# A change to a kernel

A Trainium2 kernel in raw Bass. Each change is traced through the code before it is run; then its result is given, and at the end why.

## The inputs

From the reference program:

~~~python
D_MODEL = 1024
BATCH = 1
SEQ = 512
DEPTH = 2
ATTN_HEADS = 8
HEAD_DIM = 64
ATTN_WIDTH = ATTN_HEADS * HEAD_DIM
DILATED_PATTERNS = ((128, 1), (512, 4), (2048, 16))
REL_BUCKETS = 32
REL_MAX_DISTANCE = 1024
SSD_HEADS = 16
SSD_HEADDIM = 64
SSD_INNER = SSD_HEADS * SSD_HEADDIM
SSD_GROUPS = 2
SSD_STATE = 128
SSD_XBC = SSD_INNER + 2 * SSD_GROUPS * SSD_STATE
SSD_CONV = 7
SSD_CHUNK = 128
SC_WIDTH = 512
SC_CONV = 3
MIX_WIDTH = ATTN_WIDTH + SSD_INNER + SC_WIDTH
N_IN = 3 * ATTN_WIDTH + SSD_INNER + SSD_XBC + 2 * SSD_HEADS + 3 * SC_WIDTH
D_FF = 2816
FFN_CONV = 3
EPS = 1e-6
NEG_INF = -1e30
kernel_name = "hybrid_dilated_ssd_shortconv_encoder"
_drawn_inputs = setup_inputs
def setup_inputs(seed: int = 0) -> dict:
    key = jax.random.key(seed)
    ks = jax.random.split(key, 24)
    nrm = lambda k, shape: jax.random.normal(k, shape, jnp.float32)
    dt0 = jnp.exp(jax.random.uniform(ks[8], (DEPTH, 2, SSD_HEADS), jnp.float32,
                                     math.log(1e-3), math.log(1e-1)))
    return {
        "x": nrm(ks[0], (BATCH, SEQ, D_MODEL)),
        "rel_table": 0.5 * nrm(ks[1], (REL_BUCKETS, ATTN_HEADS)),
        "norm1_g": 1.0 + 0.1 * nrm(ks[2], (DEPTH, D_MODEL)),
        "w_in": nrm(ks[3], (DEPTH, D_MODEL, N_IN)) * D_MODEL ** -0.5,
        "q_norm_g": 1.0 + 0.1 * nrm(ks[4], (DEPTH, HEAD_DIM)),
        "k_norm_g": 1.0 + 0.1 * nrm(ks[5], (DEPTH, HEAD_DIM)),
        "ssd_conv_w": nrm(ks[6], (DEPTH, SSD_CONV, SSD_XBC)) * SSD_CONV ** -0.5,
        "ssd_conv_b": 0.01 * nrm(ks[7], (DEPTH, SSD_XBC)),
        "ssd_dt_bias": dt0 + jnp.log(-jnp.expm1(-dt0)),
        "ssd_a_log": jnp.log(jax.random.uniform(ks[9], (DEPTH, 2, SSD_HEADS), jnp.float32, 1.0, 16.0)),
        "ssd_d": 1.0 + 0.1 * nrm(ks[10], (DEPTH, SSD_HEADS)),
        "ssd_norm_g": 1.0 + 0.1 * nrm(ks[11], (DEPTH, SSD_INNER)),
        "sc_conv_w": nrm(ks[12], (DEPTH, SC_CONV, SC_WIDTH)) * SC_CONV ** -0.5,
        "sc_conv_b": 0.01 * nrm(ks[13], (DEPTH, SC_WIDTH)),
        "w_out": nrm(ks[14], (DEPTH, MIX_WIDTH, D_MODEL)) * MIX_WIDTH ** -0.5,
        "norm2_g": 1.0 + 0.1 * nrm(ks[15], (DEPTH, D_MODEL)),
        "ffn_w_up": nrm(ks[16], (DEPTH, D_MODEL, 2 * D_FF)) * D_MODEL ** -0.5,
        "ffn_conv_w": nrm(ks[17], (DEPTH, FFN_CONV, 2 * D_FF)) * FFN_CONV ** -0.5,
        "ffn_conv_b": 0.01 * nrm(ks[18], (DEPTH, 2 * D_FF)),
        "ffn_w_down": nrm(ks[19], (DEPTH, D_FF, D_MODEL)) * D_FF ** -0.5,
    }
def setup_inputs(seed=0):
    import zlib
    import numpy as np
    out = dict(_drawn_inputs(seed))
    spreads = {}
    factors = {'q_norm_g': 6.744,
     'k_norm_g': 5.996,
     'ssd_conv_b': 3.958,
     'sc_conv_b': 8.0,
     'ffn_conv_b': 6.478}
    for name, (base, spread) in spreads.items():
        noise = np.random.default_rng([zlib.crc32(name.encode()), seed]).standard_normal(out[name].shape)
        drawn = base * np.exp(spread * noise) if base else spread * noise
        out[name] = __import__('jax').numpy.asarray(drawn.astype(out[name].dtype))
    for name, factor in factors.items():
        out[name] = (out[name] * factor).astype(out[name].dtype)
    return out
~~~

## The kernel

This version passes the check below. Parts that the changes do not touch are left out, as marked.

~~~python
import math
from contextlib import ExitStack
import numpy as np
import concourse.bass as bass
from concourse import mybir
F32, F32R = mybir.dt.float32, mybir.dt.float32r
ACT, ALU = mybir.ActivationFunctionType, mybir.AluOpType
P = 128
D_MODEL, SEQ, DEPTH = 1024, 512, 2
HEADS, HEAD_DIM = 8, 64
PATTERNS = ((128, 1), (512, 4), (2048, 16))
BUCKETS, MAX_DISTANCE = 32, 1024
SSD_HEADS, SSD_GROUPS = 16, 2
# ... lines 14 to 20 left out
DOWN_C = -(-FF_T // KT)
# ... lines 22 to 39 left out
XBC_ORDER = (8, 9, 10, 11, 0, 1, 2, 3, 4, 5, 6, 7)
CHUNKS = ([("qk", n) for n in range(8)] + [("dt", 0)] + [("v", j) for j in range(4)] + [("xbc", n) for n in XBC_ORDER]
# ... lines 42 to 44 left out
POS = {c: i for i, c in enumerate(CHUNKS)}
SLOTS = CHUNKS[POS["sc", 0]:POS["o2", 0]]
TILES = ([("qk", n) for n in range(8)] + [("dt", 0)] + [("xbc", n) for n in XBC_ORDER] + [("sc", j) for j in range(12)]
         + [("z", t) for t in range(8)] + [("o1", m) for m in range(8)] + [("o2", h) for h in range(16)] + [("up", j) for j in range(2 * FF_T)] + [("down", m) for m in range(KT)])
def _tile_banks():
    place, used, last = {}, {0: 0, 1: 0, 7: 0}, 1
    for kind, i in TILES:
        if kind in ("xbc", "o2", "up"):
            last = (1, 7, 0)[{"xbc": XBC_ORDER.index(i) if kind == "xbc" else 0, "o2": i, "up": i + 1}[kind] % 3]
        else:
            last = 1 - last % 7
        place[kind, i] = last, used[last]
        used[last] += 1
    return place, used
TILE_BANK, BANK_USES = _tile_banks()
XBC_BANK7 = sum(TILE_BANK["xbc", n][0] == 7 for n in XBC_ORDER)
# ... lines 61 to 66 left out
GROUP_AT = (2, 13)
SEG_AT = {GROUP_AT[h // 8] + h % 8 + (1 if h % 8 < 3 else 2): h for h in range(SSD_HEADS)}
WEIGH_AT = {GROUP_AT[h // 8] + 2 + h % 8: h for h in range(SSD_HEADS)}
PAIR_AT = {GROUP_AT[t // 4] + 4 + 2 * (t % 4): t for t in range(SSD_HEADS // 2)}
# ... lines 71 to 73 left out
        self.handle, self.per, self.now = handle, per, now
    def at(self, k):
        return self.handle, self.now[0] * self.per + k
class Steps:
    def __init__(self, eng, sem):
        self.eng, self.sem, self.n = eng, sem, 0
# ... lines 80 to 83 left out
def build_trunk(nc, a):
# ... lines 85 to 90 left out
        for n, at, shape, dt in parts:
# ... lines 92 to 98 left out
    def sem(name, per=0):
        return Count(ctx.enter_context(nc.semaphore(name)), per, now)
# ... lines 101 to 127 left out
    rm = region("region_m", 107,
# ... lines 129 to 138 left out
                ("e", 74, [P, 2, 2, SEQ], F32), ("mh_sc", 82, [P, 4, SEQ], F32R), ("ml_sc", 90, [P, 4, SEQ], F32R),
# ... lines 140 to 147 left out
    Q, K, XC, BC, V, QKSQ = (rm[n] for n in ("q_raw", "k_raw", "xc", "bc", "v", "qk_sq"))
    PTS, S, PR, BIAS = (rm[n] for n in ("probs_t", "scores", "probs", "bias_t"))
    QHI, QLO, KHI, KLO = (rm[n] for n in ("q_high", "q_low", "k_high", "k_low"))
    XT, SIN, BT, ER, EA, E = (rm[n] for n in ("x_tok", "s_in", "b_tok", "exp_rows", "exp_cs", "e"))
    HEAD_E = (E[:, 0, :, :], E[:, 1, :, :], rm["e_third"][:, :, :], SQ[:, :, :])
    SCC, CX, SCA, SCP, Z = (rm[n] for n in ("sc_c", "sc_cx", "sc_acc", "sc_prod", "z"))
    FHI, FLO, FG, FV, FS, FP = (rm[n] for n in ("ff_hi", "ff_lo", "ff_gate", "ff_val", "ff_silu", "ff_prod"))
    def mixed(part, k):
        if k < 8:
            return rm[f"m{part}_{('at', 'sc')[k // 4]}"][:, k % 4, :]
        return (rh[f"m{part}_ssd0"] if k < 12 else rm[f"m{part}_ssd1"])[:, k % 4, :]
# ... lines 159 to 161 left out
    def bank(i):
        return BANK[:, i, :]
# ... lines 164 to 175 left out
    bias_stored = sem("bias_stored")
    bias_landed = [sem(f"bias_landed{i}", 32) for i in range(4)]
    w_landed = [sem("w_landed0"), sem("w_landed1")]
    w_hi, w_lo, w_used = sem("w_hi", NCH), sem("w_lo", NCH), sem("w_used", NCH)
    evac = {b: sem(f"evac{b}", BANK_USES[b]) for b in BANK_USES}
    dve_step = sem("dve_step")
    sq_done, sq_added, ss_done = sem("sq_done", 16), sem("sq_added", 14), sem("ss_done", 4)
    ln_done, root_done, square_done = sem("ln_done", 4), sem("root_done", 4), sem("square_done", 1)
    n_hi, n_lo = sem("n_hi", 16), sem("n_lo", 16)
    y_sq, y_tree, y_hi, y_lo = sem("y_sq", 8), sem("y_tree", 4), sem("y_hi", 8), sem("y_lo", 8)
    x_part, x_added, o2_first = sem("x_part", 8), sem("x_added", 8), sem("o2_first", 8)
    qk_sq, qk_ss, qk_ln, qk_root, qk_norm = (sem(n, 8) for n in ("qk_sq_done", "qk_ss", "qk_ln", "qk_root", "qk_norm"))
    qk_high, qk_low = sem("qk_high", 8), sem("qk_low", 8)
    dt_row, r_col = sem("dt_row", 1), sem("r_col", 1)
    xbc_scaled, up_scaled, sca_scaled = sem("xbc_scaled", 12), sem("up_scaled", 2 * FF_T), sem("sca_scaled", 4)
    v_copied = sem("v_copied", 4)
    tap_first, tap_done, silu_done = sem("tap_first", 12), sem("tap_done", 12 * 5), sem("silu_done", 3)
    cx_tap, sca_done, sc_hi, sc_lo = sem("cx_tap", 4), sem("sca_done", 8), sem("sc_hi_done", 4), sem("sc_lo_done", 4)
    at_qk, at_neg, at_exp, at_p = (sem(n, UNITS) for n in ("at_qk", "at_neg", "at_exp", "at_p"))
    at_tr, at_ptc = sem("at_tr", UNITS), sem("at_ptc", UNITS)
    at_pv, at_hi, at_lo = sem("at_pv", UNITS), sem("at_hi", 4), sem("at_lo", 4)
    dt_tr, dt_x, dt_e, dt_w, dt_ln, a_exp, dt_done, lndt_done, da_done = (
        sem(n, 1) for n in ("dt_tr", "dt_x", "dt_e", "dt_w", "dt_ln", "a_exp", "dt_done", "lndt_done", "da_done"))
    cs_mm, cs_row, cs_exp, cs_tr, cs_col, dec_mm, dec_exp, ws_done = (
        sem(n, 1) for n in ("cs_mm", "cs_row", "cs_exp", "cs_tr", "cs_col", "dec_mm", "dec_exp", "ws_done"))
    tok_tr, tok_copied = sem("tok_tr", 10), sem("tok_copied", 10)
    cb_mm, cb_done, xs_done, st_mm, sin_done = sem("cb_mm", 2), sem("cb_done", 4), sem("xs_done", 12), sem("st_mm", 12), sem("sin_done", 12)
    seg_done, e_done, g_done, gs_done, y_mm = (
        sem(n, SSD_HEADS) for n in ("seg_done", "e_done", "g_done", "gs_done", "y_mm"))
    yo_mm, y_read, t_read, z_copied, y_comb = (sem(n, 8) for n in ("yo_mm", "y_read", "t_read", "z_copied", "y_comb"))
    z_done = sem("z_done", 2)
    ff_tap, ff_silu, ff_hi, ff_lo = sem("ff_tap", 2 * FF_T), sem("ff_silu_done", FF_T), sem("ff_hi_done", FF_T), sem("ff_lo_done", FF_T)
    def head_e(h):
        return HEAD_E[h % 4]
    def par(col, n=1):
        return PAR[:, now[0], col:col + n]
    def column(d, h):
        return d * DIR + h
    def direction_chunk(j):
        d, i = j % 2, j // 2
        return d, (i if d == 0 else QT - 1 - i)
    block = ctx.enter_context(nc.Block())
    @block.sync
    def _(sp):
        x_rows = a["x_t"].rearrange("(k p) s -> p k s", p=P)
        par_rows = a["params"].rearrange("l p n -> p l n")
        def load_x(i):
            sp.dma_start(X[:, 2 * i:2 * i + 2, :], x_rows[:, 2 * i:2 * i + 2, :]).then_inc(x_landed[i].handle, 16)
        sp.dma_start(PAR[:, :, 0:PA_CONV7], par_rows[:, :, 0:PA_CONV7]).then_inc(gains_landed.handle, 16)
        load_x(0)
        def bias(h):
            rows = bass.AP(scratch.tensor, h * COPIES * REL + P - 1, [[REL - 8, P // 8], [REL - 1, 8], [1, TOEP]])
            sp.dma_start(BIAS[:, h % 4, :], rows)\
# ... lines 229 to 239 left out
        def head_rows(h):
            grp, n = h // 8, h % 8
            if h == 0:
                sp.wait_ge(*rows_stored.at(32))
                sp.wait_ge(*at_pv.at(UNITS))
            if n % 4 == 3:
                sp.wait_ge(*st_mm.at(6 * grp + 6))
            if h >= 4:
                sp.wait_ge(*y_mm.at(2 * ((h - 4) // 2) + 2))
            rows = bass.AP(sum_rows.tensor, h * SEQ, [[0, P], [DIR * SEQ, 2], [1, SEQ]])
            sp.dma_start(head_e(h), rows).then_inc(rows_landed[h % 4].handle, 16)
        def pair_exps(t):
            if t >= 2:
                sp.wait_ge(*y_read.at(t - 1))
            for d in range(2):
                rows = bass.AP(sum_rows.tensor, (2 * DIR + DIR * d + 2 * t) * SEQ + (P, 0)[d], [[SEQ, 2], [0, 64], [1, SEQ - P]])
                sp.dma_start(EA[:, t % 2, d, :], rows).then_inc(ea_landed[t % 2].handle, 16)
        for layer in range(DEPTH):
            now[0] = layer
            for pos, (kind, i) in enumerate(CHUNKS):
                if kind == "dt":
                    g = layer * NCH + pos
                    sp.wait_ge(w_lo.handle, g - 1)
                    sp.dma_start(W[:, g % 2, 0:512].rearrange("p (a n) -> p a n", a=2),
                                 a["w_dt"][2 * layer:2 * layer + 2, :, :].rearrange("a p n -> p a n"))\
                        .then_inc(w_landed[g % 2].handle, 16)
                elif kind in ("o1", "o2"):
                    load(pos, a["w_out"], layer * 2 * KT + OUT_ORDER.index((i, int(kind[1]) - 1)))
                elif kind == "up":
                    load(pos, a["w_up"], layer * 2 * FF_T + i)
                elif kind == "dn":
                    last = i % DOWN_C == DOWN_C - 1
                    load(pos, a["w_down"], layer * DOWN_C * KT + i, (FF_T - (DOWN_C - 1) * KT) * P if last else CHUNK)
                else:
                    first = {"qk": C_QK, "v": C_V, "xbc": C_XBC, "z": C_Z, "sc": C_SC}[kind]
                    load(pos, a["w_in"], layer * C_DT + first + i)
# ... lines 276 to 283 stand in the diff
                    for piece in range(1, 4):
                        load_x(piece)
                    sp.dma_start(CON[:, :, :], a["constants"]).then_inc(con_landed.handle, 16)
                if layer == 0 and (kind, i) == ("qk", 1):
                    sp.dma_start(rm["onehot"][:, :], a["onehot"]).then_inc(setup_landed.handle, 16)
                    sp.dma_start(rm["log_count"][:, :], a["log_count"]).then_inc(setup_landed.handle, 16)
                    sp.dma_start(rm["table"][:, :], a["rel_table"]).then_inc(setup_landed.handle, 16)
                    sp.dma_start(PAR[:, :, PA_CONV7:PA_N], par_rows[:, :, PA_CONV7:PA_N]).then_inc(par_landed.handle, 16)
                if (kind, i) == ("v", 2):
                    if layer == 0:
                        sp.wait_ge(bias_stored.handle, 16)
                    sp.wait_ge(*w_used.at(1))
                    for h in range(4):
                        bias(h)
                for h in range(4, HEADS):
                    if kind == "xbc" and XBC_ORDER.index(i) == 2 + BLOCKS_BEFORE[4 * (h // 2 - 1) - 2] // KT:
                        sp.wait_ge(*at_neg.at(8 * (h // 2 - 1)))
                        bias(h)
        out_rows = a["out_t"].rearrange("(k p) s -> p k s", p=P)
        for m in range(KT):
            b, k = TILE_BANK["down", m]
            sp.wait_ge(*evac[b].at(k + 1))
            sp.dma_start(out_rows[:, m, :], X[:, m, :]).then_inc(x_stored.handle, 16)
        sp.wait_ge(x_stored.handle, 16 * KT)
    @block.gpsimd
    def _(pool):
# ... lines 310 to 324 left out
        def scale_states(n):
# ... lines 326 to 330 left out
            if j >= 2:
                pool.wait_ge(*st_mm.at(n - 1))
            g.tensor_tensor(SQ[:, j % 2, :].rearrange("p (h e) -> p h e", e=64), XT[:, c, :].rearrange("p (h e) -> p h e", e=64),
                            WS[:, c, col:col + 8].unsqueeze(2).to_broadcast([P, 8, 64]), ALU.mult).then_inc(xs_done.handle, 1)
# ... lines 335 to 340 left out
        def gate(t):
            pool.wait_ge(*t_read.at(t + 1))
            pool.wait_ge(*z_done.at(t // 4 + 1))
            g.tensor_tensor(XC[:, t, :], XC[:, t, :], Z[:, t % 4, :], ALU.mult).then_inc(y_comb.handle, 1)
        w_low(0)
        w_low(1)
        for layer in range(DEPTH):
            now[0] = layer
            for pos in range(POS["sc", 0]):
                low_after(*CHUNKS[pos])
                if layer == 0 and CHUNKS[pos] == ("qk", 2):
                    pool.wait_ge(bias_row.handle, 2)
                    g.dma_start(scratch[:, :, :], rm["bias_row"][:, :].unsqueeze(1).to_broadcast([HEADS, COPIES, REL]))\
                        .then_inc(bias_stored.handle, 16)
            for s, (kind, i) in enumerate(SLOTS):
                if kind == "sc" and i % 3 == 2:
                    t = i // 3
                    pool.wait_ge(*sc_hi.at(t + 1))
                    g.tensor_tensor(rm["ml_sc"][:, t, :], SCP[:, :], rm["mh_sc"][:, t, :].bitcast(F32), ALU.subtract)\
                        .then_inc(sc_lo.handle, 1)
                for grp in range(SSD_GROUPS):
                    if 0 <= s - GROUP_AT[grp] < 3:
                        for j in range(2):
                            scale_states(6 * grp + 2 * (s - GROUP_AT[grp]) + j)
                if s in WEIGH_AT:
# ... lines 366 to 374 stand in the diff
                    gate(7)
                if s == 23:
                    sum_squares(0)
            sum_squares(1)
            for m in range(KT):
                low_after("o2", m)
            for j in range(2 * FF_T):
                low_after("up", j)
                if j % 2 == 1:
                    t = j // 2
                    pool.wait_ge(*ff_hi.at(t + 1))
                    g.tensor_tensor(FLO[:, t, :], FP[:, :], FHI[:, t, :].bitcast(F32), ALU.subtract).then_inc(ff_lo.handle, 1)
            for i in range(DOWN_C * KT):
                low_after("dn", i)
    @block.scalar
    def _(act):
        sc = nc.scalar
        def w_high(n):
            act.wait_ge(w_landed[n % 2].handle, 16 * (n // 2 + 1))
            sc.activation(WHI[:, n % 2, :], W[:, n % 2, :], ACT.Copy).then_inc(w_hi.handle, 1)
        def high_after(kind, i):
            act.wait_ge(*w_used.at(POS[kind, i] + 1))
            n = now[0] * NCH + POS[kind, i] + 2
            if n < DEPTH * NCH:
                w_high(n)
        def norm_high(norm, k):
            sc.activation(HHI[:, k, :], X[:, k, :], ACT.Copy, scale=par((PA_N1, PA_N2)[norm] + k)).then_inc(n_hi.handle, 1)
# ... lines 402 to 407 left out
        def root(name, src, mean_scale):
            n = NORMS.index(name)
            act.wait_ge(*ss_done.at(n + 1))
            dst = (RSTD, RSTD2, rm["rstd_ssd1"][:, :], RSTD)[n]
# ... lines 412 to 419 left out
        def scan_high(t):
            act.wait_ge(*y_comb.at(t + 1))
            sc.activation(mixed("h", 8 + t), XC[:, t, :], ACT.Copy, scale=par(PA_SNG + t)).then_inc(y_hi.handle, 1)
        def qk_root_of(n):
            act.wait_ge(*qk_ss.at(n + 1))
            sc.activation(QKSQ[:, n, :], bank(6 + n % 2), ACT.Ln, bias=EPSC[:, 1 - n // 4:2 - n // 4],
                          scale=1.0 if n < 4 else 1.0 / HEAD_DIM).then_inc(qk_ln.handle, 1)
            act.wait_ge(*qk_ln.at(n + 1))
            sc.activation(QKSQ[:, n, :], QKSQ[:, n, :], ACT.Exp, scale=-0.5).then_inc(qk_root.handle, 1)
        def split_high(n):
            act.wait_ge(*qk_norm.at(n + 1))
            sc.activation((QHI, KHI)[n // 4][:, n % 4, :], (Q, K)[n // 4][:, n % 4, :], ACT.Copy).then_inc(qk_high.handle, 1)
        def centre_tap(i):
            n = XBC_ORDER[i]
            b, _ = TILE_BANK["xbc", n]
            col = PA_CONV7 + 8 * n
            act.wait_ge(*xbc_scaled.at(i + 1))
            sc.activation(conv_tile(n), bank(b), ACT.Identity, bias=par(col + 7), scale=par(col + 3)).then_inc(tap_first.handle, 1)
        def at_soft(u):
            act.wait_ge(*at_neg.at(u + 1))
            if u >= 4:
                act.wait_ge(*at_tr.at(u - 3))
            sc.activation(PR[:, u % 4, :], S[:, u % 2, :], ACT.Exp, bias=NEGMAX[:, u % 4:u % 4 + 1], scale=-1.0,
                          accum_out=DEN[:, u % 4:u % 4 + 1]).then_inc(at_exp.handle, 1)
        def at_evac(u):
            act.wait_ge(*at_tr.at(u + 1))
            if u >= 4:
                act.wait_ge(*at_pv.at(u - u % 2 - 2))
            sc.activation(PTS[:, u % 4, :, :], bank(4 + u % 2).rearrange("p (j i) -> p j i", i=P), ACT.Copy).then_inc(at_ptc.handle, 1)
        def at_out(t):
            act.wait_ge(*at_pv.at(8 * t + 8))
            sc.activation(rm["mh_at"][:, t, :], bank(6), ACT.Copy).then_inc(at_hi.handle, 1)
        act.wait_ge(eps_done.handle, 2)
        for layer in range(DEPTH):
            now[0] = layer
            sc.preload_act_table_set("natural_log_exp_and_others")
            if layer == 0:
                act.wait_ge(gains_landed.handle, 16)
                for k in range(KT):
                    act.wait_ge(x_landed[k // 2].handle, 16)
                    norm_high(0, k)
                    if k == 1:
                        w_high(0)
                for k in range(KT):
                    first_square(k)
                    if k == 3:
                        w_high(1)
            root("norm1", bank(6), 1.0 / D_MODEL)
            for n in range(8):
                b, k = TILE_BANK["qk", n]
                high_after("qk", n)
                act.wait_ge(*evac[b].at(k + 1))
                sc.activation(QKSQ[:, n, :], (Q, K)[n // 4][:, n % 4, :], ACT.Square).then_inc(qk_sq.handle, 1)
                if n >= 1:
                    qk_root_of(n - 1)
                if n >= 3:
                    split_high(n - 3)
            high_after("dt", 0)
            qk_root_of(7)
            split_high(5)
            high_after("v", 0)
            split_high(6)
            split_high(7)
            high_after("v", 1)
# ... lines 484 to 487 left out
            sc.activation(RCOL[:, :], bank(6).rearrange("p (c n) -> p c n", n=P)[:, :, 64], ACT.Copy).then_inc(r_col.handle, 1)
            act.wait_ge(*dt_w.at(1))
            sc.activation(SM[:, 3, :], SM[:, 2, :], ACT.Ln).then_inc(dt_ln.handle, 1)
            high_after("v", 2)
            act.wait_ge(*dt_done.at(1))
            sc.activation(SM[:, 2, :], SM[:, 2, :], ACT.Ln).then_inc(lndt_done.handle, 1)
            high_after("v", 3)
            act.wait_ge(*r_col.at(1))
            for c in range(QT):
                sc.activation(V[:, c, :], bank(2 + c), ACT.Copy, scale=RCOL[:, c:c + 1]).then_inc(v_copied.handle, 1)
            at_soft(0)
            at_soft(1)
            high_after("xbc", XBC_ORDER[0])
            centre_tap(0)
            for p in range(PAIRS):
                if p:
                    at_evac(2 * p - 2)
                    at_evac(2 * p - 1)
                for n in range(1, 12):
                    if LAST_PAIR[n] == p - 1:
                        centre_tap(n)
                if p + 1 < PAIRS:
                    at_soft(2 * p + 2)
                    at_soft(2 * p + 3)
                for n in range(1, 12):
                    if LAST_PAIR[n] == p:
                        high_after("xbc", XBC_ORDER[n])
                if p and p % 4 == 0:
                    at_out(p // 4 - 1)
            centre_tap(11)
            at_evac(UNITS - 2)
            at_evac(UNITS - 1)
            for s, (kind, i) in enumerate(SLOTS):
                if s in SEG_AT:
# ... lines 522 to 534 stand in the diff
                    sc.activation(T[0:64, 0, :], BANK[0:64, 2, :], ACT.Copy).then_inc(cs_row.handle, 1)
                    sc.activation(ER[0:64, :], BANK[0:64, 2, :], ACT.Exp).then_inc(cs_exp.handle, 1)
                    act.wait_ge(*dec_mm.at(1))
                    sc.activation(EW[:, :, :], bank(4).rearrange("p (c n) -> p c n", n=P), ACT.Exp).then_inc(dec_exp.handle, 1)
                    for b in (0, 1, 7):
                        last = max(k for (kd, _), (bk, k) in TILE_BANK.items() if kd == "xbc" and bk == b)
                        act.wait_ge(*evac[b].at(last + 1))
# ... lines 542 to 547 stand in the diff
                        act.wait_ge(*tok_tr.at(5 * grp + n + 1))
                        dst = BT[:, :, :].rearrange("p c n -> p (c n)") if n == 0 else XT[:, n - 1, :]
                        sc.activation(dst, bank((2, 4, 5, 6, 7)[n]), ACT.Copy).then_inc(tok_copied.handle, 1)
                if kind == "sc" and i % 3 == 1:
                    t = i // 3
                    b, n = TILE_BANK[kind, i]
                    act.wait_ge(*evac[b].at(n + 1))
                    if t:
                        act.wait_ge(*sc_hi.at(t))
                    sc.activation(SCA[:, :], CX[:, :], ACT.Identity, bias=par(PA_SC + 4 * t + 3), scale=par(PA_SC + 4 * t + 1))\
                        .then_inc(cx_tap.handle, 1)
                if 20 <= s < 24:
                    scan_square(s - 20)
                    scan_high(s - 20)
                if s == 25:
                    act.wait_ge(*y_read.at(8))
                    for t in range(4, 7):
                        scan_high(t)
                if s == 26:
                    scan_high(7)
                    root("ssd0", bank(6), 1.0 * SSD_GROUPS / SSD_W)
                    for t in range(4, 7):
                        scan_square(t)
            scan_square(7)
            for m in range(KT):
# ... lines 573 to 577 left out
                high_after("o2", m)
                if m == 0:
                    root("ssd1", bank(6), 1.0 * SSD_GROUPS / SSD_W)
# ... lines 581 to 589 left out
            for j in range(2 * FF_T):
                t, col = j // 2, PA_FF + 4 * j
                b, _ = TILE_BANK["up", j]
                high_after("up", j)
# ... lines 594 to 600 left out
                if j % 2 == 1:
                    b, n = TILE_BANK["up", j - 1]
                    act.wait_ge(*evac[b].at(n + 1))
                    if t:
                        act.wait_ge(*ff_hi.at(t))
                    sc.activation(FS[:, :], FG[:, t % 2, :], ACT.Silu).then_inc(ff_silu.handle, 1)
            for i in range(DOWN_C * KT):
                high_after("dn", i)
                if i % DOWN_C == DOWN_C - 1 and layer + 1 < DEPTH:
                    b, n = TILE_BANK["down", i // DOWN_C]
                    act.wait_ge(*evac[b].at(n + 1))
# ... lines 612 to 616 left out
    def _(dve):
# ... lines 618 to 621 left out
        def setup():
            for r in range(2):
                dve.wait_ge(bias_mm.handle, r + 1)
                v.tensor_tensor(rm["bias_row"][:, 512 * r:512 * r + 512], BANK[0:HEADS, 4 + r, :],
                                rm["log_count"][:, 512 * r:512 * r + 512], ALU.add).then_inc(bias_row.handle, 1)
# ... lines 627 to 652 left out
        def xbc_scale(i):
            b, _ = TILE_BANK["xbc", XBC_ORDER[i]]
            dve.wait_ge(*w_used.at(POS["xbc", XBC_ORDER[i]] + 1))
            v.tensor_tensor(bank(b), bank(b), RSTD, ALU.mult).then_inc(xbc_scaled.handle, 1)
        def tap(i, m):
            n = XBC_ORDER[i]
            b, _ = TILE_BANK["xbc", n]
# ... lines 660 to 669 left out
            if m == 5:
                ins.then_inc(evac[b].handle, 1)
            else:
                ins.then_inc(tap_done.handle, 1)
        def qk_scale(n):
            src = (Q, K)[n // 4][:, n % 4, :]
            dve.wait_ge(*qk_root.at(n + 1))
            dve.wait_ge(*evac[TILE_BANK["qk", n][0]].at(TILE_BANK["qk", n][1] + 1))
# ... lines 678 to 697 left out
        def at_low(t):
            dve.wait_ge(*at_hi.at(t + 1))
            v.tensor_tensor(rm["ml_at"][:, t, :], bank(6), rm["mh_at"][:, t, :].bitcast(F32), ALU.subtract).then_inc(at_lo.handle, 1)
# ... lines 701 to 706 left out
                    at = slice(P * c, P * c + P)
                    ins = v.tensor_scalar(head_e(h)[:, d, at], head_e(h)[:, d, at], AS[:, c, column(d, h):column(d, h) + 1], 80.0,
                                          ALU.subtract, ALU.min)
            ins.then_inc(seg_done.handle, 1)
        def weigh(h):
            dve.wait_ge(*e_done.at(h + 1))
            v.tensor_tensor(head_e(h), head_e(h), CB[:, :, :], ALU.mult).then_inc(g_done.handle, 1)
        def combine(t):
            dve.wait_ge(*y_mm.at(2 * t + 2))
            step(v.scalar_tensor_tensor(XC[:, t, :], XC[:, t, :], par(PA_D + t), bank(6 + t % 2), ALU.mult, ALU.add))
            dve.wait_ge(*yo_mm.at(t + 1))
            dve.wait_ge(*ea_landed[t % 2].at(32 * (t // 2 + 1)))
            spans = (slice(P, SEQ), slice(0, SEQ - P))
            if t:
                dve.wait_ge(*t_read.at(t))
            for d in range(2):
                step(v.tensor_tensor(T[:, d, spans[d]], BANK[:, 4 + d, spans[d]], EA[:, t % 2, d, :], ALU.mult))
            v.tensor_tensor(XC[:, t, spans[0]], XC[:, t, spans[0]], T[:, 0, spans[0]], ALU.add).then_inc(y_read.handle, 1)
        def mask_products(grp):
            dve.wait_ge(*cb_mm.at(grp + 1))
            for d in range(2):
                v.tensor_tensor(chunks(CB[:, d, :]), chunks(bank(6)), con[("le", "ge")[d]].unsqueeze(1).to_broadcast([P, QT, P]),
                                ALU.mult).then_inc(cb_done.handle, 1)
        def state_in(n):
# ... lines 731 to 738 stand in the diff
            dve.wait_ge(*sin_done.at(n - 1))
            step(v.tensor_tensor(T[:, d, :].rearrange("p (h e) -> p h e", e=64), SIN[:, d, i - 1, :].rearrange("p (h e) -> p h e", e=64),
                                 EW[:, c, col:col + 8].unsqueeze(2).to_broadcast([P, 8, 64]), ALU.mult))
            dve.wait_ge(*st_mm.at(n + 1))
            v.tensor_tensor(SIN[:, d, i, :], bank(4 + d), T[:, d, :], ALU.add).then_inc(sin_done.handle, 1)
        for layer in range(DEPTH):
            now[0] = layer
            if layer == 0:
                dve.wait_ge(gains_landed.handle, 16)
                for k in range(KT):
                    dve.wait_ge(x_landed[k // 2].handle, 16)
                    norm_low(0, k)
                for k in range(1, KT):
                    first_add(k)
            root_ready("norm1")
            for n in range(8):
                b, _ = TILE_BANK["qk", n]
                dve.wait_ge(*w_used.at(POS["qk", n] + 1))
                v.tensor_tensor((Q, K)[n // 4][:, n % 4, :], bank(b), RSTD, ALU.mult).then_inc(evac[b].handle, 1)
                if n == 0:
                    v.tensor_tensor(RSTD2, RSTD, RSTD, ALU.mult).then_inc(square_done.handle, 1)
                    v.tensor_copy(T[64:128, 0, :], RS[64:128, 0, :]).then_inc(dt_row.handle, 1)
                if n == 0 and layer == 0:
                    setup()
                if n >= 2:
                    qk_scale(n - 2)
                if n >= 4:
                    split_low(n - 4)
            b, _ = TILE_BANK["dt", 0]
            dve.wait_ge(*w_used.at(POS["dt", 0] + 1))
            v.tensor_tensor(T[0:64, 0, :], BANK[0:64, b, :], RS[0:64, 0, :], ALU.mult).then_inc(evac[b].handle, 1)
# ... lines 770 to 808 left out
                    at_neg_max(2 * p + 3)
                for n in range(12):
                    if n == 0 and p == 0 or n and LAST_PAIR[n] == p - 1:
                        for m in range(6):
                            tap(n, m)
                for n in range(1, 12):
                    if LAST_PAIR[n] == p:
                        xbc_scale(n)
            for m in range(6):
                tap(11, m)
            for s, (kind, i) in enumerate(SLOTS):
                if s == 0:
                    at_low(3)
                    dve.wait_ge(*dec_exp.at(1))
                    v.tensor_tensor(WS[:, :, :], EW[:, :, 0:64], DT[:, :, :], ALU.mult).then_inc(ws_done.handle, 1)
                if s == 1:
                    dve.wait_ge(*cs_tr.at(1))
                    dve.wait_ge(*lndt_done.at(1))
                    step(v.tensor_tensor(AS[:, :, :].rearrange("p c n -> p (c n)"), BANK[:, 3, 0:256], SM[:, 2, :], ALU.subtract))
                    dve.sem_inc(cs_col.handle, 1)
                if s in SEG_AT:
                    seg(SEG_AT[s])
                for grp in range(SSD_GROUPS):
                    if s == GROUP_AT[grp] + 1:
                        mask_products(grp)
                    if 0 <= s - GROUP_AT[grp] - 1 < 3:
                        for j in range(2):
                            state_in(6 * grp + 2 * (s - GROUP_AT[grp] - 1) + j)
                b, n = TILE_BANK[kind, i]
                if kind == "sc" and i % 3 == 0:
                    dve.wait_ge(*w_used.at(POS[kind, i] + 1))
                    if s == 0:
                        dve.wait_ge(*square_done.at(1))
                    v.tensor_tensor(SCC[:, :], bank(b), RSTD2, ALU.mult).then_inc(evac[b].handle, 1)
                if kind == "sc" and i % 3 == 1:
                    b0, n0 = TILE_BANK[kind, i - 1]
                    dve.wait_ge(*w_used.at(POS[kind, i] + 1))
                    dve.wait_ge(*evac[b0].at(n0 + 1))
                    v.tensor_tensor(CX[:, :], bank(b), SCC[:, :], ALU.mult).then_inc(evac[b].handle, 1)
                if kind == "sc" and i % 3 == 2:
                    t = i // 3
                    dve.wait_ge(*w_used.at(POS[kind, i] + 1))
                    if t:
                        dve.wait_ge(*sc_lo.at(t))
# ... lines 853 to 860 stand in the diff
                if s in WEIGH_AT:
                    weigh(WEIGH_AT[s])
                low_after(kind, i)
                if s in PAIR_AT:
                    combine(PAIR_AT[s])
                if kind == "sc" and i % 3 == 1:
                    t = i // 3
                    dve.wait_ge(*cx_tap.at(t + 1))
                    for tp, o in ((0, -1), (2, 1)):
                        lo, hi = max(0, -o), SEQ - max(0, o)
                        v.scalar_tensor_tensor(SCA[:, lo:hi], CX[:, lo + o:hi + o], par(PA_SC + 4 * t + tp), SCA[:, lo:hi],
                                               ALU.mult, ALU.add).then_inc(sca_done.handle, 1)
                        dve.wait_ge(*sca_done.at(2 * t + 1 + tp // 2))
                if kind == "z":
                    dve.wait_ge(*w_used.at(POS[kind, i] + 1))
                    if i < 4:
                        dve.wait_ge(*sc_lo.at(4))
                    else:
                        dve.wait_ge(*y_comb.at(i - 3))
                    v.tensor_tensor(Z[:, i % 4, :], bank(b), RSTD, ALU.mult).then_inc(evac[b].handle, 1)
                if 20 <= s < 24:
                    scan_low(s - 20)
                if s == 25:
# ... lines 884 to 886 left out
            for m in range(KT):
                b1, n1 = TILE_BANK["o1", m]
                dve.wait_ge(*evac[b1].at(n1 + 1))
                for half in range(2):
                    b, n = TILE_BANK["o2", 2 * m + half]
# ... lines 892 to 895 left out
                    v.tensor_tensor(T[:, half, :], bank(b), (RSTD2, rm['rstd_ssd1'][:, :])[half], ALU.mult).then_inc(evac[b].handle, 1)
                    dve.wait_ge(*evac[b].at(n + 1))
# ... lines 898 to 911 left out
            for j in range(2 * FF_T):
                t, col = j // 2, PA_FF + 4 * j
                b, n = TILE_BANK["up", j]
# ... lines 915 to 919 left out
                v.scalar_tensor_tensor(acc[:, 0:SEQ - 1], BANK[:, b, 1:SEQ], par(col + 2), acc[:, 0:SEQ - 1], ALU.mult, ALU.add)\
                    .then_inc(evac[b].handle, 1)
                if j % 2 == 1:
                    dve.wait_ge(*evac[b].at(n + 1))
# ... lines 924 to 928 left out
            for m in range(KT):
                b, n = TILE_BANK["down", m]
                dve.wait_ge(*w_used.at(POS["dn", DOWN_C * m + DOWN_C - 1] + 1))
                v.tensor_tensor(X[:, m, :], bank(b), X[:, m, :], ALU.add).then_inc(evac[b].handle, 1)
# ... lines 933 to 939 left out
    def _(pe):
        mm, transpose = nc.tensor.matmul, nc.tensor.transpose
        def bias_rows():
            pe.wait_ge(setup_landed.handle, 48)
            for r in range(2):
                mm(BANK[0:HEADS, 4 + r, :], rm["table"][:, :], rm["onehot"][:, 512 * r:512 * r + 512], start=True, stop=True)\
# ... lines 946 to 950 left out
        def tile_bank(kind, i):
            b, k = TILE_BANK[kind, i]
            if now[0] or k:
                pe.wait_ge(*evac[b].at(k))
# ... lines 955 to 958 left out
        def block_of(kind, i, k, width=P):
            s = weights(kind, i) if k == 0 else (now[0] * NCH + POS[kind, i]) % 2
            b = tile_bank(kind, i) if k == 0 else TILE_BANK[kind, i][0]
# ... lines 962 to 965 left out
        def tile(kind, i, width=P):
# ... lines 967 to 978 left out
        def qk_sum(n):
            b, k = TILE_BANK["qk", n]
# ... lines 981 to 1039 left out
        def to_tokens(grp):
            pe.wait_ge(*silu_done.at(2 + grp))
            if grp:
                pe.wait_ge(*y_read.at(4))
                pe.wait_ge(*g_done.at(8))
            else:
                pe.wait_ge(*cs_exp.at(1))
                pe.wait_ge(*cs_row.at(1))
                pe.wait_ge(*dec_exp.at(1))
                pe.wait_ge(*at_lo.at(4))
                pe.wait_ge(*evac[7].at(XBC_BANK7))
            for c in range(QT):
                ins = transpose(BANK[:, 2, P * c:P * c + P], BC[:, grp, P * c:P * c + P], con["ident"])
            ins.then_inc(tok_tr.handle, 1)
            for c in range(QT):
                for m in range(4):
                    ins = transpose(BANK[:, 4 + c, P * m:P * m + P], XC[:, 4 * grp + m, P * c:P * c + P], con["ident"])
                ins.then_inc(tok_tr.handle, 1)
        def chunk_products(grp):
            pe.wait_ge(*tok_copied.at(5 * grp + 5))
            for c in range(QT):
                at = slice(P * c, P * c + P)
                ins = mm(BANK[:, 6, at], BC[:, grp, at], BC[:, 2 + grp, at], start=True, stop=True)
            ins.then_inc(cb_mm.handle, 1)
        def chunk_state(n):
            grp, j = n // 6, n % 6
            d, c = direction_chunk(j)
            pe.wait_ge(*xs_done.at(n + 1))
            if j >= 2:
                pe.wait_ge(*sin_done.at(n - 1))
            mm(bank(4 + d), BT[:, c, :], SQ[:, j % 2, :], start=True, stop=True).then_inc(st_mm.handle, 1)
        def within(t):
            pe.wait_ge(*gs_done.at(2 * t + 2))
            if t % 4 == 0:
                pe.wait_ge(*cb_done.at(2 * (t // 4) + 2))
            if t >= 2:
                pe.wait_ge(*y_read.at(t - 1))
            for c in range(QT):
                for h in (2 * t, 2 * t + 1):
                    half = 64 * (h % 2)
                    ins = mm(BANK[half:half + 64, 6 + t % 2, P * c:P * c + P], XT[:, c, 64 * (h % 8):64 * (h % 8) + 64],
                             head_e(h)[:, 0, P * c:P * c + P], start=True, stop=True)
                    if c == QT - 1:
                        ins.then_inc(y_mm.handle, 1)
        def from_states(t):
            grp, at = t // 4, slice(P * (t % 4), P * (t % 4) + P)
            pe.wait_ge(*sin_done.at(6 * grp + 6))
            if t:
                pe.wait_ge(*y_read.at(t))
            for i in range(QT - 1):
                for d in range(2):
                    c = i + 1 if d == 0 else QT - 2 - i
                    ins = mm(BANK[:, 4 + d, P * c:P * c + P], SIN[:, d, i, at], BC[:, 2 + grp, P * c:P * c + P],
                             start=True, stop=True)
            ins.then_inc(yo_mm.handle, 1)
        def output_first(m):
            s, b = weights("o1", m), tile_bank("o1", m)
            for k in range(KT):
                at = slice(P * k, P * k + P)
                ins = products(bank(b), WHI[:, s, at], WLO[:, s, at], mixed("h", k), mixed("l", k), k == 0, k == KT - 1)
            ins.then_inc(w_used.handle, 1)
        def output_scan(m):
            s = weights("o2", m)
            for grp in range(SSD_GROUPS):
                b = tile_bank("o2", 2 * m + grp)
                for k in range(4):
                    if m == 0:
                        pe.wait_ge(*y_lo.at(4 * grp + k + 1))
                    at = slice(P * (4 * grp + k), P * (4 * grp + k) + P)
                    ins = products(bank(b), WHI[:, s, at], WLO[:, s, at], mixed("h", 8 + 4 * grp + k), mixed("l", 8 + 4 * grp + k),
                                   k == 0, k == 3)
                ins.then_inc((o2_first, w_used)[grp].handle, 1)
        for layer in range(DEPTH):
# ... lines 1113 to 1129 left out
            b, n = TILE_BANK["dt", 0]
            pe.wait_ge(*evac[b].at(n + 1))
# ... lines 1132 to 1159 left out
            for s, (kind, i) in enumerate(SLOTS):
# ... lines 1161 to 1172 left out
                for grp in range(SSD_GROUPS):
                    if s == GROUP_AT[grp]:
                        to_tokens(grp)
                    if s == GROUP_AT[grp] + 1:
                        chunk_products(grp)
                    if 0 <= s - GROUP_AT[grp] - 1 < 3:
                        for j in range(2):
                            chunk_state(6 * grp + 2 * (s - GROUP_AT[grp] - 1) + j)
# ... lines 1181 to 1244 left out
    sc = np.stack([_blocks(m, KT) for m in (wc, wxin, wb)], axis=2).reshape(DEPTH, 12, P, CHUNK)
# ... lines 1246 to 1286 left out
~~~

## The check

Each version is built for the chip and then run in the instruction-level simulator with its race detector on. The run must end, and the outputs must be finite and agree with the reference within bounds. A version can fail by a data race, a semaphore race, a deadlock, NaN or inf, wrong values, a read of memory that it has not written, or a refusal by the build. The simulator fills memory that was never written with NaN and refuses most reads of bytes that still belong to an earlier tile. The race detector takes semaphore waits and drains, with what follows from them, as order. Queue order serves between TensorE's matmuls and transposes, except in the row-tile case below; on another engine it does not order a compute instruction's write after an earlier compute instruction's read, whatever the distance. It also counts as data races, when nothing orders them, two engines on one PSUM bank and 32-partition quadrant, reads included; two matmuls from different row tiles of one tiling mode into one bank and quadrant; and two Pool instructions in which different Q7 cores both read or both write the same 16 partitions, the cores being counted from each operand's start partition. A wait on an engine's compute instruction covers its earlier compute instructions. Most reads of SBUF or PSUM bytes last written under another tensor's name are refused, padding included.

## Change 1, to the kernel above

~~~diff
--- before.py
+++ after.py
@@ -276,8 +276,8 @@
                 slot = pos - POS["sc", 0]
                 if slot == 4:
                     store_rows()
-                if slot - 2 in SEG_AT:
-                    head_rows(SEG_AT[slot - 2])
+                if slot - 1 in SEG_AT:
+                    head_rows(SEG_AT[slot - 1])
                 if slot - 1 in PAIR_AT:
                     pair_exps(PAIR_AT[slot - 1])
                 if layer == 0 and (kind, i) == ("qk", 0):
@@ -366,9 +366,9 @@
                     add_directions(WEIGH_AT[s])
                 if s in PAIR_AT:
                     add_backward(PAIR_AT[s])
-                if s in (16, 17):
-                    gate(2 * (s - 16))
-                    gate(2 * (s - 16) + 1)
+                if s in (17, 18):
+                    gate(2 * (s - 17))
+                    gate(2 * (s - 17) + 1)
                 if s in (20, 21, 22):
                     gate(s - 16)
                 if s == 24:
@@ -522,13 +522,17 @@
                     h = SEG_AT[s]
                     act.wait_ge(*seg_done.at(h + 1))
                     sc.activation(head_e(h), head_e(h), ACT.Exp).then_inc(e_done.handle, 1)
+                high_after(kind, i)
                 if s and SLOTS[s - 1] in (("z", 3), ("z", 7)):
                     for last in (SLOTS[s - 1][1] - 1, SLOTS[s - 1][1]):
                         b, n = TILE_BANK["z", last]
                         act.wait_ge(*evac[b].at(n + 1))
                     sc.activation(Z[:, :, :], Z[:, :, :], ACT.Silu).then_inc(z_done.handle, 1)
                     sc.preload_act_table_set("natural_log_exp_and_others")
-                high_after(kind, i)
+                if kind == "sc" and i % 3 == 2:
+                    b, n = TILE_BANK[kind, i]
+                    act.wait_ge(*evac[b].at(n + 1))
+                    sc.activation(rm["mh_sc"][:, i // 3, :], SCP[:, :], ACT.Copy).then_inc(sc_hi.handle, 1)
                 if s == 0:
                     at_out(3)
                     act.wait_ge(*cs_mm.at(1))
@@ -542,6 +546,11 @@
                     for part in (BC[:, :, :], XC[:, 0:4, :], XC[:, 4:8, :]):
                         sc.activation(part, part, ACT.Silu).then_inc(silu_done.handle, 1)
                     sc.preload_act_table_set("natural_log_exp_and_others")
+                for grp in range(SSD_GROUPS):
+                    if s == GROUP_AT[grp] + 1:
+                        for d in range(2):
+                            act.wait_ge(*st_mm.at(6 * grp + d + 1))
+                            sc.activation(SIN[:, d, 0, :], bank(4 + d), ACT.Copy).then_inc(sin_done.handle, 1)
                 if s in GROUP_AT:
                     grp = GROUP_AT.index(s)
                     for n in range(5):
@@ -731,8 +740,6 @@
             grp, j = n // 6, n % 6
             (d, c), i = direction_chunk(j), j // 2
             if i == 0:
-                dve.wait_ge(*st_mm.at(n + 1))
-                v.tensor_copy(SIN[:, d, 0, :], bank(4 + d)).then_inc(sin_done.handle, 1)
                 return
             dve.wait_ge(*(t_read.at(4) if grp else rows_stored.at(32)))
             col = 64 + column(d, 8 * grp)
@@ -853,8 +860,6 @@
                     v.tensor_tensor(bank(b), bank(b), RSTD, ALU.mult).then_inc(sca_scaled.handle, 1)
                     dve.wait_ge(*sca_scaled.at(t + 1))
                     v.tensor_tensor(SCP[:, :], bank(b), SCA[:, :], ALU.mult).then_inc(evac[b].handle, 1)
-                    dve.wait_ge(*evac[b].at(n + 1))
-                    v.tensor_copy(rm["mh_sc"][:, t, :], SCP[:, :]).then_inc(sc_hi.handle, 1)
                 if kind == "o1":
                     dve.wait_ge(*w_used.at(POS[kind, i] + 1))
                     v.tensor_tensor(X[:, i, :], bank(b), X[:, i, :], ALU.add).then_inc(evac[b].handle, 1)
~~~

### Trace

1. The hunks, in order.
 - SP: `head_rows` fires at `slot - 1 in SEG_AT`, one slot earlier. It touches `head_e`, `rows_landed`, and waits on `st_mm` and `y_mm`.
 - Pool: `gate(0..3)` moves from s = 16, 17 to s = 17, 18. It touches XC, Z and `y_comb`.
 - ACT: `high_after` now precedes the Z `Silu`. The `mh_sc` copy and its `sc_hi` increment arrive from DVE.
 - ACT: at s = GROUP_AT + 1 it copies banks 4 and 5 to `SIN[:, d, 0, :]` and increments `sin_done`.
 - DVE: `state_in` with i == 0 loses its `st_mm` wait, copy and increment.
 - DVE: the `mh_sc` copy and its `evac` wait go.

2. Slot tables. GROUP_AT = (2, 13). SEG_AT gives s = 3, 4, 5, 7..11 for heads 0..7 and 14, 15, 16, 18..22 for heads 8..15. WEIGH_AT gives 4..11 and 15..22. PAIR_AT gives 6, 8, 10, 12, 17, 19, 21, 23. The lines of CHUNKS that place z are left out. TILES lists 12 sc, 8 z, 8 o1, which would put z0 at 12, z4 at 16 and z7 at 19.

3. SP hunk. Head 0 goes out at slot 4, after `store_rows()` in the same slot, and waits `rows_stored.at(32)`. Head 3 goes out at slot 8 and waits `st_mm` 6, which PE issues at s = 5. Head 4 goes out at slot 9 and waits `y_mm` 2, from `within(0)`, whose call site is left out. Head 15 goes out at slot 23 and waits `y_mm` 12. Each buffer's reuse is still guarded by `y_mm`, and e_third/SQ by `st_mm`. No ordering is lost here, since the waits are inside the function.

4. The `sc_hi` hunk. ACT waits `evac[b].at(n + 1)`, the count of the `SCP` write, then copies SCP (F32) to `mh_sc` (F32R) in SBUF, legal for ACT. Pool's subtraction waits `sc_hi.at(t + 1)`. The next SCP write on DVE waits `sc_lo.at(t)`, which follows `sc_hi` t, so it is ordered after ACT's read. ACT's next SCA write waits `sc_hi.at(t)`, its own earlier increment, and that ACT copy had waited for the evac of the SCP write, which read SCA. SCA remains protected. This hunk closes.

5. SIN hunk, who writes and counts. Before, DVE made all 12 `sin_done` increments per layer in order, so count n + 1 meant that state n was done. Now ACT makes those for n = 0, 1, 6, 7 and DVE those for n = 2..5 and 8..11. The total is still 2·(2 + 4) = 12. The operands are legal, as ACT reads PSUM and writes SBUF. The first copy at s = 3 waits `st_mm` 1 and the second `st_mm` 2, so both read finished matmuls.

6. Can count 2 be reached without ACT's second copy? Trace group 0. PE issues `chunk_state(0)` into bank 4 (`st_mm` 1) and `chunk_state(1)` into bank 5 (`st_mm` 2). ACT copies bank 4: `sin_done` = 1. PE `chunk_state(2)` waits `sin_done.at(1)` and `xs_done` 3, and overwrites bank 4: `st_mm` 3. Pool's `scale_states(2)` waits only `st_mm.at(1)`.
 DVE `state_in(2)` waits `rows_stored`, `sin_done.at(1)`, then `st_mm.at(3)`, adds bank 4 to T and increments `sin_done`. None of these waits requires ACT's copy of bank 5. DVE's increment can be the second, leaving ACT's for n = 1 as the third.

7. Does something on another path order them? ACT's s = 3 sequence is the head 0 exp, `high_after` for slot 3, then the SIN copies. DVE's `low_after` at s = 3 depends on the `w_high` of that `high_after`, which is before the copies. DVE's s = 4 begins with `seg(1)`, whose rows come from SP at slot 5. SP's load there waits low splits of slot 3, made from ACT's `high_after` of slot 1, again earlier. `weigh(0)`, waiting on `e_done` 1, comes after `state_in(2)` and `e_done` 1 precedes the copies anyway. PE weights for slot 4 need only `high_after` of slot 2. The Exp of head 1, at ACT's s = 4, is after the copies, but nothing before `state_in(2)` waits on it. No printed path includes ACT's second increment.

8. Consequence. `chunk_state(3)` waits `sin_done.at(2)` before writing bank 5, and `state_in(3)` waits the same count before reading `SIN[:, 1, 0, :]`. Both waits can be met by ACT's n = 1 or by DVE's n = 2 increment. That is a wait that different increments can meet, and behind it stand an unprotected bank 5 read and an unprotected SIN read. Group 1 repeats it: `sin_done.at(8)` can be met by n = 7 or n = 8.

9. The gate hunk. ACT's z `Silu` at s = 16 now sits behind `high_after`, which waits `w_used` of slot 16. PE's slot 16 tile needs an older bank's evac, not z_done, so this is no cycle. Pool's `gate(0)` at s = 17 comes after `add_directions(10)` and `add_backward(4)`. DVE runs z4 with `dve.wait_ge(*y_comb.at(i - 3))`, that is `y_comb` 1, at s = 16 if z is contiguous, and only at s = 17 does `weigh(10)` increment `g_done` to 11.
 The bodies of `add_directions` and `add_backward` are left out. If `add_directions(10)` waits for head 10's product, Pool waits for DVE's s = 17 while DVE waits for Pool's `gate(0)`: a hang. This needs left-out lines for both the wait and z4's slot, though the read of the product makes such a wait likely.

10. Weighing. The `sin_done` fault stands on printed lines, exists on every schedule as a missing order, and is met at s = 4 of layer 0. The probable hang comes at s = 16, later. The forecast is a semaphore race on `sin_done`, with a deadlock as the main alternative if the run stops before races are reported.

Verdict before the run: it fails with a semaphore race (chance of passing: 4 in 100).

### Result

The version failed with a semaphore race.

~~~text
SemaphoreRace: DVE (I-4314) increments semaphore 200:sin_done from 2 to 3 and is not ordered after PE (I-8316)'s wait for it >= 2, which can be met by Activation (I-1951) (incremented it to 2) and also by this update: on hardware the wait may pass after either.
~~~

## Trying a fix

Steps 6 to 8 found it: DVE I-4314 is `state_in(2)`, PE I-8316 the `chunk_state(3)` wait for 2, and Activation I-1951 the bank 5 copy. DVE must wait for both copies in each group. Step 9's likely hang needs `gate` before `add_directions(10)`.

~~~diff
--- before.py
+++ after.py
@@ -363,11 +363,11 @@
                         for j in range(2):
                             scale_states(6 * grp + 2 * (s - GROUP_AT[grp]) + j)
+                if s in (17, 18):
+                    gate(2 * (s - 17))
+                    gate(2 * (s - 17) + 1)
                 if s in WEIGH_AT:
                     add_directions(WEIGH_AT[s])
                 if s in PAIR_AT:
                     add_backward(PAIR_AT[s])
-                if s in (17, 18):
-                    gate(2 * (s - 17))
-                    gate(2 * (s - 17) + 1)
                 if s in (20, 21, 22):
                     gate(s - 16)
@@ -744,5 +744,5 @@
             dve.wait_ge(*(t_read.at(4) if grp else rows_stored.at(32)))
             col = 64 + column(d, 8 * grp)
-            dve.wait_ge(*sin_done.at(n - 1))
+            dve.wait_ge(*sin_done.at(max(n - 1, 6 * grp + 2)))
             step(v.tensor_tensor(T[:, d, :].rearrange("p (h e) -> p h e", e=64), SIN[:, d, i - 1, :].rearrange("p (h e) -> p h e", e=64),
                                  EW[:, c, col:col + 8].unsqueeze(2).to_broadcast([P, 8, 64]), ALU.mult))
~~~

DVE's third increment now follows both ACT increments, so the PE wait for 2 counts only those; group 1 gets the same order at 8. ACT's seventh follows DVE's sixth through `y_read` 4 and `st_mm` 7. With `gate(0)` first at s = 17, z4 needs nothing from DVE's own s = 17. The remaining risk is the earlier `head_rows`, whose buffers may overlay tensors in left-out lines; a pass is likelier. Chance of passing: 80 in 100.

The patched version passed the check.

The run confirms that the patched version passes; it was not run on a chip. The `max(...)` wait cures the race, as both copies of a group now precede DVE's first increment in it. It gives up the overlap of `state_in(2)` with ACT's bank 5 copy. Moving `gate` rests partly on left-out lines, z4's slot and the body of `add_directions`, and no run tested it alone.

## Why change 1 failed

The rule is in the message: a wait for a count may pass after any set of increments that reaches it. An increment outside that set is safe when it is ordered after the wait, or after the increments that the wait counted.

Before the change DVE made all 12 increments of a layer in its own order, each for a state it had just written, so count n + 1 named state n.

A chip could be harmed (not run): PE could write bank 5 while ACT reads it, which the Trainium skill's PSUM page calls a collision error with wrong read data. DVE could also read `SIN[:, 1, 0, :]` before ACT writes it.

The trace in hindsight. Step 6 decided it: `state_in(2)` needs no wait that includes ACT's second copy. Steps 7 and 8 followed that to the reported wait.

Step 3 is false in "e_third/SQ by `st_mm`". The `n % 4 == 3` test guards only the fourth entry of `HEAD_E`, which is SQ. Head 2, on e_third, waits on neither `st_mm` nor `y_mm`, and later heads on e_third wait on `y_mm`. Its "No ordering is lost here" does not follow from its reason: a call one slot earlier also loses whatever order the later slot's load gave, and the body of `load` is left out. The patched run passed without that order.

Step 6's "waits only" is not shown, as lines 326 to 330, in `scale_states`, are left out; the message bears out the step's conclusion.

Step 9's hang rests on left-out lines, the slot of z4 and the body of `add_directions`, as it says. The runs do not settle it: the failing run reported the race, and the patched version runs these gates ahead of `add_directions` at s = 17 and 18.

To carry over. When some increments of a counting semaphore move to another engine, check for each wait whether an increment of either engine could come in place of one that the count is meant to name. Here it was the old engine's next increment that could come before the new engine's. Each increment that the wait does not count and that could come in place of one that it counts must be ordered after the wait or after the increments that it counts.
